# A change to a kernel

A Trainium2 kernel in Tile for eight cores. Each change is traced through the code before it is run; then its result is given, and at the end why.

## The inputs

From the reference program:

~~~python
D_MODEL = 2048
BATCH = 1
SEQ = 512
DEPTH = 1
HEAD_DIM = 128
CONV_WIDTH = D_MODEL // 2
CONV_GROUPS = CONV_WIDTH // HEAD_DIM
DIL_PAIRS = ((128, 1), (512, 4), (2048, 16))
N_DIL = len(DIL_PAIRS)
HEADS_PER_DIL = (D_MODEL // 2) // HEAD_DIM
N_PAT_HEADS = N_DIL * HEADS_PER_DIL
ATTN_OUT_WIDTH = HEADS_PER_DIL * HEAD_DIM
MIX_WIDTH = CONV_WIDTH + ATTN_OUT_WIDTH
QKV_WIDTH = N_PAT_HEADS * HEAD_DIM
PROJ_WIDTH = 3 * CONV_WIDTH + 3 * QKV_WIDTH
SPLITS = [CONV_WIDTH, 2 * CONV_WIDTH, 3 * CONV_WIDTH,
          3 * CONV_WIDTH + QKV_WIDTH, 3 * CONV_WIDTH + 2 * QKV_WIDTH]
D_FF = 256 * (-(-(8 * D_MODEL) // (3 * 256)))
N_BUCKETS = 32
MAX_DISTANCE = 2048
BLK = 128
LN_EPS = 1e-5
ALPHA = (2 * DEPTH) ** 0.25
BETA = (8 * DEPTH) ** -0.25
kernel_name = "hybrid_conv_dilated_attn_deepnorm_layer"
_drawn_inputs = setup_float32
def setup_float32(seed: int = 0) -> dict:
    key = jax.random.key(0)
    ks = jax.random.split(key, 13)
    f32 = jnp.float32
    col_scale = jnp.concatenate([
        jnp.full((CONV_WIDTH,), BETA, f32),
        jnp.ones((2 * CONV_WIDTH + 2 * QKV_WIDTH,), f32),
        jnp.full((QKV_WIDTH,), BETA, f32)])
    return {
        "x": jax.random.normal(ks[0], (BATCH, SEQ, D_MODEL), f32),
        "w_in": jax.random.normal(ks[1], (DEPTH, D_MODEL, PROJ_WIDTH), f32) * (D_MODEL ** -0.5) * col_scale,
        "conv_mix_w": jax.random.normal(ks[2], (DEPTH, 3, CONV_WIDTH), f32) * (3 ** -0.5),
        "w_out": jax.random.normal(ks[3], (DEPTH, MIX_WIDTH, D_MODEL), f32) * (MIX_WIDTH ** -0.5) * BETA,
        "ln1_g": 1.0 + 0.02 * jax.random.normal(ks[4], (DEPTH, D_MODEL), f32),
        "ln1_b": 0.02 * jax.random.normal(ks[5], (DEPTH, D_MODEL), f32),
        "w_up": jax.random.normal(ks[6], (DEPTH, D_MODEL, 2 * D_FF), f32) * (D_MODEL ** -0.5) * BETA,
        "ffn_conv_w": jax.random.normal(ks[7], (DEPTH, 3, 2 * D_FF), f32) * (3 ** -0.5),
        "ffn_conv_b": 0.02 * jax.random.normal(ks[8], (DEPTH, 2 * D_FF), f32),
        "w_down": jax.random.normal(ks[9], (DEPTH, D_FF, D_MODEL), f32) * (D_FF ** -0.5) * BETA,
        "ln2_g": 1.0 + 0.02 * jax.random.normal(ks[10], (DEPTH, D_MODEL), f32),
        "ln2_b": 0.02 * jax.random.normal(ks[11], (DEPTH, D_MODEL), f32),
        "rel_bias": 0.2 * jax.random.normal(ks[12], (N_BUCKETS, N_PAT_HEADS), f32),
    }
def setup_float32(seed=0):
    import zlib
    import numpy as np
    out = dict(_drawn_inputs(seed))
    spreads = {}
    factors = {'ln1_g': 7.775,
     'ln1_b': 7.433,
     'ffn_conv_b': 8.0,
     'ln2_g': 8.202,
     'ln2_b': 8.328,
     'rel_bias': 8.0}
    for name, (base, spread) in spreads.items():
        noise = np.random.default_rng([zlib.crc32(name.encode()), seed]).standard_normal(out[name].shape)
        drawn = base * np.exp(spread * noise) if base else spread * noise
        out[name] = __import__('jax').numpy.asarray(drawn.astype(out[name].dtype))
    for name, factor in factors.items():
        out[name] = (out[name] * factor).astype(out[name].dtype)
    return out
def setup_inputs():
    return {k: jnp.asarray(v).astype(jnp.bfloat16) for k, v in setup_float32(0).items()}
~~~

## The kernel

This version passes the check below.

~~~python
import math
import ml_dtypes
import numpy as np
import concourse.bass as bass
from concourse import mybir
ALL = [list(range(8))]
BF = mybir.dt.bfloat16
F32 = mybir.dt.float32
ALU = mybir.AluOpType
ACT = mybir.ActivationFunctionType
AX = mybir.AxisListType
D = 2048
S = 512
HALF = 256
HD = 128
DILS = (1, 4, 16)
DFF = 5632
FC = DFF // 8
KT = D // 128
ALPHA = 2.0 ** 0.25
SCALE = HD ** -0.5
EPS = 1e-5
NEG = -1e30
def input_shard_spec():
    return {}
def _bucket(dist):
    n = np.maximum(dist, 1).astype(np.float32)
    large = 16 + (np.log(n / 16) / math.log(2048 / 16) * 16).astype(np.int32)
    large = np.minimum(large, 31)
    return np.where(dist < 16, dist, large).astype(np.int32)
def _onehot():
    m = np.zeros((33, 3, 640), np.float32)
    dist = 511 - np.arange(640)
    for g, dil in enumerate(DILS):
        ok = (dist >= 0) & (dist % dil == 0) & (dist // dil <= 128)
        b = _bucket(np.clip(dist, 0, None))
        for j in range(640):
            m[b[j] if ok[j] else 32, g, j] = 1.0
    return m.astype(ml_dtypes.bfloat16)
def kernel(tc, ins, outs):
    nc = tc.nc
    out = outs[0]
    x, w_in, w_up = ins["x"], ins["w_in"], ins["w_up"]
    pid = nc.sync.partition_id()
    gpid = nc.gpsimd.partition_id()
    ET = mybir.EngineType
    SYNC = mybir.DependencyInfo(mybir.DependencyClass.Sync, mybir.DependencyReason.DATA)
    def after(later, earlier):
        tc.add_manual_dep(later.ins, earlier.ins.name, SYNC, reason="paces the weight loads")
    bf16 = ml_dtypes.bfloat16
    onehot_d = nc.inline_tensor(_onehot(), name="onehot_c")
    ident_d = nc.inline_tensor(np.eye(128).astype(bf16), name="ident_c")
    flip_d = nc.inline_tensor(np.eye(128)[::-1].copy().astype(bf16), name="flip_c")
    p = np.arange(128)
    blk = ((p[:, None] // 8) == (p[None, :] // 8)).astype(np.float32) / D
    blk_d = nc.inline_tensor(blk, name="blk_c")
    sel = np.zeros((32, 4, 128), np.float32)
    for i in range(4):
        for c in range(8):
            sel[8 * i + c, i, c::8] = 1.0
    sel_d = nc.inline_tensor(sel.astype(bf16), name="sel_c")
    scr = nc.dram_tensor("bias_scr", [3, 640], BF)
    O_WIN, O_XT, O_WUP, O_HT, O_R1, O_WOUT = 0, 49152, 65536, 110592, 126976, 143360
    O_STRIP = O_WOUT + 8192
    O_QK = O_STRIP + 3072
    O_V = O_QK + 6144
    O_CV = O_V + 3072
    O_Y = O_CV + 5152
    O_S = O_Y + 2048
    O_PART = O_S + 5120 + 2 * 2560 + 2560
    O_MISC = O_PART + 2 * 4096
    O_FF = O_QK + 1024
    O_UB = O_WOUT
    MAIN = O_MISC
    with (
        tc.sbuf_pool(name="main", bufs=1) as mp,
        tc.sbuf_pool(name="small", bufs=1) as sp,
        tc.psum_pool(name="ps", bufs=1) as pp,
        tc.manual_schedule(engines={ET.PE, ET.DVE, ET.Activation, ET.Pool, ET.SP}),
    ):
        def T(shape, dt, off, name):
            return mp.tile(shape, dt, name=name, offset=off)
        def psum(tag, shape=(128, 512), dt=F32):
            n = {"mm": 3, "s": 2, "pt": 1, "y": 1, "misc": 1}[tag]
            return pp.tile(list(shape), dt, tag=tag, bufs=n, name="ps_" + tag)
        loads = []
        def paced(dma, gate=None):
            if len(loads) >= 2:
                after(dma, loads[-2])
            if gate is not None:
                after(dma, gate)
            loads.append(dma)
        def wload(tile, base):
            return nc.sync.dma_start(
                tile,
                w_in[0, :, bass.ds(pid * 128 + base, 128)].rearrange("(k p) c -> p k c", p=128),
            )
        xs = [T([128, D], BF, O_WUP + 4096 * t, f"xs{t}") for t in range(4)]
        wq = [T([128, KT, 128], BF, O_WIN + 4096 * i, f"wq{i}") for i in range(6)]
        wv = T([128, 3, KT, 128], BF, O_WIN + 4096 * 6, "wv")
        wc = [T([128, KT, 128], BF, O_WIN + 4096 * (9 + i), f"wc{i}") for i in range(3)]
        ident = sp.tile([128, 128], BF, name="ident")
        nc.scalar.dma_start(ident[:], ident_d[:, :])
        tbl = sp.tile([33, 3], BF, name="tbl")
        nc.vector.memset(tbl[32:33, :], NEG)
        with nc.allow_non_contiguous_dma(reason="32 table entries"):
            for g in range(3):
                nc.gpsimd.dma_start(tbl[0:32, g:g + 1], ins["rel_bias"][:, bass.ds(gpid + g * 8, 1)])
        def xload(t):
            return nc.sync.dma_start(xs[t][:], x[0, t * 128:(t + 1) * 128, :])
        xload(0)
        xload(1)
        xload(2)
        dq0 = wload(wq[0][:], 3072)
        loads.append(xload(3))
        oh = T([33, 3, 640], BF, O_PART, "oh")
        nc.scalar.dma_start(oh[:], onehot_d[:, :, :])
        flip = sp.tile([128, 128], BF, name="flip")
        nc.scalar.dma_start(flip[:], flip_d[:, :])
        dq1 = wload(wq[1][:], 6144)
        after(dq1, dq0)
        loads.append(dq1)
        for g in (1, 2):
            paced(wload(wq[2 * g][:], 3072 + g * 1024))
            paced(wload(wq[2 * g + 1][:], 6144 + g * 1024))
        for g in range(3):
            paced(wload(wv[:, g], 9216 + g * 1024))
        for i in range(3):
            paced(wload(wc[i][:], 1024 * (0, 2, 1)[i]))
        blk_s = sp.tile([128, 128], F32, name="blk")
        sel_s = sp.tile([32, 4, 128], BF, name="sel")
        gbr = T([32, 256], BF, O_PART + 7680, "gbr")
        cwm = sp.tile([3, 128], BF, name="cwm")
        cwr = sp.tile([44, 128], BF, name="cwr")
        def col(tap, i):
            return 40 + tap if i == 5 else (5 * tap + i if i < 5 else 20 + 5 * tap + i - 6)
        def param_loads():
            nc.gpsimd.dma_start(blk_s[:], blk_d[:, :])
            nc.gpsimd.dma_start(sel_s[:], sel_d[:, :, :])
            for i, n in enumerate(("ln1_g", "ln1_b", "ln2_g", "ln2_b")):
                nc.gpsimd.dma_start(gbr[8 * i:8 * i + 8, :], ins[n][0, :].rearrange("(c f) -> c f", c=8))
            nc.gpsimd.dma_start(cwm[:], ins["conv_mix_w"][0, :, bass.ds(gpid * 128, 128)])
            fw, fb = ins["ffn_conv_w"], ins["ffn_conv_b"]
            for part in range(2):
                base = part * DFF
                for t in range(3):
                    nc.gpsimd.dma_start(
                        cwr[20 * part + 5 * t:20 * part + 5 * t + 5, :],
                        fw[0, t, bass.ds(gpid * FC + base, 640)].rearrange("(i c) -> i c", c=128),
                    )
                nc.gpsimd.dma_start(
                    cwr[20 * part + 15:20 * part + 20, :],
                    fb[0, bass.ds(gpid * FC + base, 640)].rearrange("(i c) -> i c", c=128),
                )
                nc.gpsimd.dma_start(
                    cwr[40:43, 64 * part:64 * part + 64], fw[0, :, bass.ds(gpid * FC + base + 640, 64)]
                )
                nc.gpsimd.dma_start(
                    cwr[43:44, 64 * part:64 * part + 64], fb[0:1, bass.ds(gpid * FC + base + 640, 64)]
                )
        wout = T([128, 2, D], BF, O_WOUT, "wout")
        for i in range(2):
            paced(nc.sync.dma_start(wout[:, i, :], ins["w_out"][0, bass.ds(pid * 128 + 1024 * i, 128), :]))
        xres = [sp.tile([128, 256], BF, name=f"xres{t}") for t in range(4)]
        for t in range(4):
            paced(nc.sync.dma_start(
                xres[t][:], x[0, bass.ds(pid * 16 + t * 128, 16), :].rearrange("p (c f) -> (p c) f", c=8)
            ))
        xT = T([128, KT, S], BF, O_XT, "xT")
        qk = [T([128, S], BF, O_QK + 1024 * i, f"qk{i}") for i in range(6)]
        def xpose(t):
            for k0, n, tag, eng in (
                (0, 8, "s", nc.vector.tensor_copy),
                (8, 5, ("pt", "misc")[t % 2], nc.scalar.copy),
                (13, 3, "s", nc.vector.tensor_copy),
            ):
                pt = psum(tag, (128, n, 128), BF)
                for j in range(n):
                    k = k0 + j
                    nc.tensor.transpose(pt[:, j, :], xs[t][:, k * 128:(k + 1) * 128], ident[:])
                eng(xT[:, k0:k0 + n, t * 128:(t + 1) * 128], pt[:])
        def evict_qk(i, ps):
            if i % 2 == 0:
                nc.scalar.mul(qk[i][:], ps[:], SCALE)
            else:
                nc.vector.tensor_copy(qk[i][:], ps[:])
        def proj_qk(i):
            ps = psum("mm")
            for k in range(KT):
                nc.tensor.matmul(ps[:], wq[i][:, k, :], xT[:, k, :], start=k == 0, stop=k == KT - 1)
            evict_qk(i, ps)
        warm = T([128, 256], BF, O_S + 7168, "warm")
        nc.vector.memset(warm[:], 0.0)
        def keep_warm(n):
            ps = psum("y", (128, 256))
            for _ in range(n):
                nc.tensor.matmul(ps[:], warm[:, 0:128], warm[:], start=True, stop=True)
        keep_warm(14)
        xpose(0)
        xpose(1)
        ps0 = psum("mm")
        def proj_q0(t):
            sl = slice(t * 128, (t + 1) * 128)
            for k in range(KT):
                nc.tensor.matmul(ps0[:, sl], wq[0][:, k, :], xT[:, k, sl], start=k == 0, stop=k == KT - 1)
        xpose(2)
        keep_warm(8)
        proj_q0(0)
        proj_q0(1)
        proj_q0(2)
        xpose(3)
        proj_q0(3)
        evict_qk(0, ps0)
        bvec = T([1, 3, 640], BF, O_PART + 3840, "bvec")
        def bias_row(g, tags):
            for hh in range(2):
                ps = psum(tags[hh], (1, 320))
                nc.tensor.matmul(ps[:], tbl[:, g:g + 1], oh[:, g, hh * 320:(hh + 1) * 320], start=True, stop=True)
                eng = (nc.vector.tensor_copy, nc.scalar.copy)[hh]
                eng(bvec[:, g, hh * 320:(hh + 1) * 320], ps[:])
        bias_row(0, ("s", "s"))
        proj_qk(1)
        bias_row(1, ("s", "s"))
        bias_row(2, ("y", "misc"))
        nc.gpsimd.dma_start(scr[:, :].unsqueeze(0), bvec[:])
        strips = T([128, 3, 512], BF, O_STRIP, "strips")
        rows = T([128, 3, 512], BF, O_S, "rows")
        nc.gpsimd.dma_start(rows[:], bass.AP(scr, 0, [[1, 128], [640, 3], [1, 512]]))
        param_loads()
        mhalf = sp.tile([128, 2], F32, name="mhalf")
        nc.gpsimd.memset(mhalf[:], -0.5)
        proj_qk(2)
        proj_qk(3)
        proj_qk(4)
        proj_qk(5)
        for g in range(3):
            ps = psum(("s", "s", "misc")[g])
            nc.tensor.matmul(ps[:], flip[:], rows[:, g, :], start=True, stop=True)
            nc.vector.tensor_copy(strips[:, g, :], ps[:])
        GB = sp.tile([128, 4, 256], BF, name="GB")
        cw = sp.tile([128, 47], F32, name="cw")
        def params():
            for i in range(2):
                ps = psum("mm")
                for j in range(2):
                    nc.tensor.matmul(
                        ps[:, 256 * j:256 * j + 256], sel_s[:, 2 * i + j, :], gbr[:], start=True, stop=True
                    )
                nc.scalar.copy(GB[:, 2 * i:2 * i + 2, :].rearrange("p a b -> p (a b)"), ps[:])
            ps = psum("misc", (128, 48), BF)
            nc.tensor.transpose(ps[:, 0:44], cwr[:], ident[0:44, 0:44])
            nc.tensor.transpose(ps[:, 44:47], cwm[:], ident[0:3, 0:3])
            nc.vector.tensor_copy(cw[:], ps[:, 0:47])
        V = T([128, 4, 384], BF, O_V, "V")
        u_sb = T([128, S], BF, O_CV, "u_sb")
        tcv = T([128, S + 8], F32, O_CV + 1024, "tcv")
        ccv = T([128, S], F32, O_CV + 1024 + 2080, "ccv")
        yT = [T([128, S], BF, O_Y + 1024 * i, f"yT{i}") for i in range(2)]
        nc.vector.memset(tcv[:, 0:2], 0.0)
        def v_tile(t):
            ps = psum("mm")
            for k in range(KT):
                nc.tensor.matmul(
                    ps[:, 0:384], xT[:, k, t * 128:(t + 1) * 128], wv[:, :, k, :], start=k == 0, stop=k == KT - 1
                )
            nc.scalar.copy(V[:, t, :], ps[:, 0:384])
        def conv(i, h):
            lo, hi = h * HALF, (h + 1) * HALF
            ps = psum("mm")
            for k in range(KT):
                nc.tensor.matmul(ps[:, 0:HALF], wc[i][:, k, :], xT[:, k, lo:hi], start=k == 0, stop=k == KT - 1)
            if i == 0:
                nc.scalar.copy(u_sb[:, lo:hi], ps[:, 0:HALF])
            elif i == 1:
                nc.vector.tensor_tensor(tcv[:, 2 + lo:2 + hi], u_sb[:, lo:hi], ps[:, 0:HALF], ALU.mult)
                c_ = ccv[:, lo:hi]
                nc.scalar.activation(c_, tcv[:, lo:hi], ACT.Identity, scale=cw[:, 44:45])
                for tap in (1, 2):
                    nc.vector.scalar_tensor_tensor(
                        c_, tcv[:, lo + tap:hi + tap], cw[:, 44 + tap:45 + tap], c_, ALU.mult, ALU.add
                    )
            else:
                nc.vector.tensor_tensor(yT[0][:, lo:hi], ccv[:, lo:hi], ps[:, 0:HALF], ALU.mult)
        att = {}
        def scores(n):
            spans, off = [], 0
            for g in range(3):
                k0 = max(0, n - 1) if g == 0 else 0
                spans.append((g, k0, off))
                off += 128 * (n + 1 - k0)
            W = off
            s_sb = T([128, 1280], F32, O_WUP + 34816 + 5120 * (n % 2), f"s_sb{n}")
            for g, k0, o in spans:
                w = 128 * (n + 1 - k0)
                ps = psum(("s", "s", "y")[g])
                nc.tensor.matmul(
                    ps[:, 0:w], qk[2 * g][:, n * 128:(n + 1) * 128], qk[2 * g + 1][:, k0 * 128:(n + 1) * 128],
                    start=True, stop=True,
                )
                nc.vector.tensor_tensor(s_sb[:, o:o + w], ps[:, 0:w], strips[:, g, 512 - w:512], ALU.add)
            st = sp.tile([128, 4], F32, tag="attst", bufs=2, name="attst")
            nc.vector.reduce_max(st[:, 0:1], s_sb[:, 0:W], axis=AX.X, negate=True)
            P = T([128, W], BF, O_S + (0, 768, 2304, 4352)[n], f"P{n}")
            nc.scalar.activation(P[:], s_sb[:, 0:W], ACT.Exp, bias=st[:, 0:1], accum_out=st[:, 1:2])
            att[n] = (P, [(g, k0 + j, o + 128 * j) for g, k0, o in spans for j in range(n + 1 - k0)], st)
        def scaleP(n):
            P, blocks, st = att[n]
            nc.vector.reciprocal(st[:, 2:3], st[:, 1:2])
            nc.vector.tensor_scalar(P[:], P[:], st[:, 2:3], None, ALU.mult)
        def probsT(n):
            P, blocks, _ = att[n]
            PT = T([128, 1280], BF, O_S + 6912 + 2560 * (n % 2), f"PT{n}")
            half = (len(blocks) + 1) // 2
            for b0, nb, tag in ((0, half, "pt"), (half, len(blocks) - half, "misc")):
                pt = psum(tag, (128, 1024), BF)
                for j in range(nb):
                    o = blocks[b0 + j][2]
                    nc.tensor.transpose(pt[:, j * 128:(j + 1) * 128], P[:, o:o + 128], ident[:])
                eng = nc.vector.tensor_copy if b0 == 0 else nc.scalar.copy
                eng(PT[:, b0 * 128:(b0 + nb) * 128], pt[:, 0:nb * 128])
            att[n] = (PT, blocks)
        def values(n):
            PT, blocks = att[n]
            py = psum("y", (128, 128))
            for i, (g, kb, o) in enumerate(blocks):
                nc.tensor.matmul(
                    py[:], V[:, kb, g * 128:(g + 1) * 128], PT[:, i * 128:(i + 1) * 128],
                    start=i == 0, stop=i == len(blocks) - 1,
                )
            nc.scalar.copy(yT[1][:, n * 128:(n + 1) * 128], py[:])
        npart = [0]
        def send_tile(cc, sem, recv, lhs, rhs, ks, t, late=False, fine=False, hook=None):
            part = T([128, 8, 256], BF, O_PART + 4096 * (npart[0] % 2), f"part{npart[0]}")
            npart[0] += 1
            inc = 0
            pss = {}
            def mms(c, idx):
                for j in idx:
                    k = ks[j]
                    nc.tensor.matmul(
                        pss[c][:], lhs(k)[:, t * 128:(t + 1) * 128], rhs(k, c), start=j == 0, stop=j == len(ks) - 1
                    )
            last = len(ks) - 1
            if late:
                for c in range(3):
                    pss[c] = psum("mm")
                    mms(c, range(last))
            for c in range(4):
                if c not in pss:
                    pss[c] = psum("mm")
                    mms(c, range(last))
                mms(c, (last,))
                ps = pss[c]
                dst = part[:, 2 * c:2 * c + 2, :].rearrange("p a b -> p (a b)")
                if fine and c == 3:
                    nc.scalar.copy(dst[:, 0:256], ps[:, 0:256])
                    nc.vector.tensor_copy(dst[:, 256:512], ps[:, 256:512])
                elif fine or c % 2 == 0:
                    nc.scalar.copy(dst, ps[:])
                else:
                    nc.vector.tensor_copy(dst, ps[:])
                if fine:
                    for e in (2 * c, 2 * c + 1):
                        inc += cc.remote_dma_broadcast_einops(
                            recv[e:128:8, :, :], part[:, e, :], remote_sem=sem, rearrange="R (S p) f -> S p R f"
                        )
                if hook is not None:
                    hook(c)
            if not fine:
                inc = cc.remote_dma_broadcast_einops(
                    recv[:], part[:], remote_sem=sem, rearrange="R (S p) c f -> S (p c) R f"
                )
            cc.wait_inc(sem, inc, acquire=[recv[:]])
        ln = {}
        stats = {}
        def norm_a(key, n, j, recv, resid, on_pe=False):
            if j == 0:
                stats[key] = sp.tile([128, 5, n], F32, tag=f"lnst{n}", bufs=2, name="lnst")
            st = stats[key]
            z = sp.tile([128, 256], F32, tag="z", bufs=4, name="z")
            zz = sp.tile([128, 256], F32, tag="zz", bufs=2, name="zz")
            if on_pe:
                ps = psum("y", (128, 256))
                for r in range(8):
                    nc.tensor.matmul(ps[:], ident[:], recv[:, r, :], start=r == 0, stop=r == 7)
                acc = ps[:]
            else:
                nc.vector.tensor_reduce(zz[:], recv[:].rearrange("p r f -> p f r"), AX.X, ALU.add)
                acc = zz[:]
            nc.vector.scalar_tensor_tensor(z[:], resid[:], ALPHA, acc, ALU.mult, ALU.add, accum_out=st[:, 0, j:j + 1])
            zq = sp.tile([128, 256], F32, tag="zq", bufs=2, name="zq")
            nc.scalar.activation(zq[:], z[:], ACT.Square, accum_out=st[:, 1, j:j + 1])
            ln[key, j] = z
        def norm_b(key, n, gi, outs_, tag="misc"):
            st = stats[key]
            pm = psum(tag, (128, 2, n))
            nc.tensor.matmul(pm[:], blk_s[:], st[:, 0:2, :], start=True, stop=True)
            nc.vector.tensor_copy(st[:, 2, :], pm[:, 0, :])
            nc.vector.tensor_tensor(st[:, 3, :], st[:, 2, :], st[:, 2, :], ALU.mult)
            nc.vector.scalar_tensor_tensor(st[:, 4, :], pm[:, 1, :], EPS, st[:, 3, :], ALU.add, ALU.subtract)
            nc.gpsimd.tensor_tensor(st[:, 4, :], st[:, 4, :], mhalf[:, 0:n], ALU.pow)
            for j in range(n):
                z = ln[key, j]
                nc.vector.scalar_tensor_tensor(z[:], z[:], st[:, 2, j:j + 1], GB[:, gi, :], ALU.subtract, ALU.mult)
            for j in range(n):
                z = ln[key, j]
                nc.vector.scalar_tensor_tensor(
                    outs_[j][:], z[:], st[:, 4, j:j + 1], GB[:, gi + 1, :], ALU.mult, ALU.add
                )
        h1 = [sp.tile([128, 256], BF, name=f"h1_{t}") for t in range(4)]
        hT = [T([128, 8, 512], BF, O_HT + 8192 * h, f"hT{h}") for h in range(2)]
        recv1 = [T([128, 8, 256], BF, O_R1 + 4096 * t, f"recv1_{t}") for t in range(4)]
        def gather_h(cc, sem, h):
            hs = sp.tile([128, 2, 8, 2, 16], BF, tag="hs", bufs=2, name="hs")
            for t in range(2):
                hh = h1[2 * h + t]
                pt = psum(("misc", "pt")[t], (128, 2, 128), BF)
                for j in range(2):
                    nc.tensor.transpose(pt[:, j, :], hh[:, j * 128:(j + 1) * 128], ident[:])
                src = pt[:].rearrange("d j (p c) -> d j c p", c=8)
                for j in range(2):
                    if t == 0:
                        nc.vector.tensor_copy(hs[:, j, :, t, :], src[:, j])
                    else:
                        nc.scalar.copy(hs[:, j, :, t, :], src[:, j])
            inc = cc.remote_dma_broadcast_einops(
                hT[h][:], hs[:].rearrange("d j c t p -> d (j c t p)"), remote_sem=sem, repeat="R p f -> S p R f"
            )
            cc.wait_inc(sem, inc, acquire=[hT[h][:]])
        wup = [T([128, 4, 2 * FC], BF, O_WUP + 11264 * q, f"wup{q}") for q in range(4)]
        wdn = T([128, 6, D], BF, O_WIN, "wdn")
        actT = T([128, 6, S], BF, O_WIN + 24576 + 32768, "actT")
        ub = T([128, 11, S + 2], BF, O_UB, "ub")
        nff = [0]
        def load_up(q, gate=None):
            rows_ = slice(q * 512, (q + 1) * 512)
            for (dst0, src0, n) in ((0, 0, 704), (768, DFF, 640), (704, DFF + 640, 64)):
                paced(nc.sync.dma_start(
                    wup[q][:, :, dst0:dst0 + n],
                    w_up[0, rows_, bass.ds(pid * FC + src0, n)].rearrange("(k p) c -> p k c", p=128),
                ), gate)
        def load_down(gate):
            for i in range(5):
                paced(nc.sync.dma_start(wdn[:, i, :], ins["w_down"][0, bass.ds(pid * FC + i * 128, 128), :]), gate)
            paced(nc.sync.dma_start(wdn[0:64, 5, :], ins["w_down"][0, bass.ds(pid * FC + 640, 64), :]), gate)
        def up_conv(i, h):
            lo, hi = h * HALF, (h + 1) * HALF
            ps = psum(("mm", "s")[nff[0] % 2])
            po = ps[:, 0:HALF].rearrange("c (t r p) -> c t r p", t=2, r=8)
            hv = hT[h][:].rearrange("d r (j c t p) -> d j c t r p", j=2, c=8, t=2)
            for kt in range(KT):
                nc.tensor.matmul(
                    po, wup[kt // 4][:, kt % 4, i * 128:(i + 1) * 128], hv[:, kt % 2, kt // 2], start=kt == 0, stop=kt == KT - 1
                )
            nc.scalar.copy(ub[:, i, 2 + lo:2 + hi], ps[:, 0:HALF])
            cv = T([128, HALF], F32, O_FF + 1024 * (nff[0] % 6), f"cv{nff[0]}")
            nff[0] += 1
            nc.scalar.activation(
                cv[:], ps[:, 0:HALF], ACT.Identity, bias=cw[:, col(3, i):col(3, i) + 1],
                scale=cw[:, col(2, i):col(2, i) + 1],
            )
            for tap in (1, 0):
                nc.vector.scalar_tensor_tensor(
                    cv[:], ub[:, i, tap + lo:tap + hi], cw[:, col(tap, i):col(tap, i) + 1], cv[:], ALU.mult, ALU.add
                )
            return cv
        pend = []
        def gate_flush():
            while pend:
                i, h, ca, cg = pend.pop()
                lo, hi = h * HALF, (h + 1) * HALF
                sg = sp.tile([128, HALF], BF, tag="sg", bufs=2, name="sg")
                if cg is None:
                    nc.scalar.activation(sg[0:64, :], ca[64:128, :], ACT.Silu)
                    nc.vector.tensor_tensor(actT[0:64, 5, lo:hi], ca[0:64, :], sg[0:64, :], ALU.mult)
                else:
                    nc.scalar.activation(sg[:], cg[:], ACT.Silu)
                    nc.vector.tensor_tensor(actT[:, i, lo:hi], ca[:], sg[:], ALU.mult)
        def up_pair(i, h):
            ca = up_conv(i, h)
            gate_flush()
            cg = None if i == 5 else up_conv(6 + i, h)
            pend.append((i, h, ca, cg))
        def store(t, fin):
            nc.sync.dma_start(
                out[0, t * 128:(t + 1) * 128, :].rearrange("(r p) (c f) -> (p c) r f", r=8, c=8), fin[:]
            )
        mix = (lambda k: yT[k], lambda k, c: wout[:, k, c * 512:(c + 1) * 512], (1, 0))
        down = (lambda k: actT[:, k, :], lambda k, c: wdn[:, k, c * 512:(c + 1) * 512], (5, 0, 1, 2, 3, 4))
        v_tile(0)
        scores(0)
        v_tile(1)
        scores(1)
        scaleP(0)
        params()
        conv(0, 0)
        nc.gpsimd.memset(wdn[64:128, 5, :], 0.0)
        probsT(0)
        scores(2)
        scaleP(1)
        conv(1, 0)
        values(0)
        probsT(1)
        conv(2, 0)
        values(1)
        scaleP(2)
        with tc.collective(
            replica_groups=ALL, shared_outs=[r[:] for r in recv1] + [hT[0][:]], sems=5
        ) as cc:
            load_up(0)
            load_up(1)
            send_tile(cc, cc.sems[0], recv1[0], *mix, 0)
            send_tile(cc, cc.sems[1], recv1[1], *mix, 1)
            scores(3)
            scaleP(3)
            for q in (2, 3):
                load_up(q, cc.last_trigger)
            v_tile(2)
            norm_a("mA", 2, 0, recv1[0], xres[0])
            norm_a("mA", 2, 1, recv1[1], xres[1])
            v_tile(3)
            probsT(2)
            conv(0, 1)
            values(2)
            probsT(3)
            norm_b("mA", 2, 0, h1[0:2], "s")
            conv(1, 1)
            values(3)
            gather_h(cc, cc.sems[4], 0)
            conv(2, 1)
            send_tile(cc, cc.sems[2], recv1[2], *mix, 2, late=True)
            send_tile(cc, cc.sems[3], recv1[3], *mix, 3)
            load_down(cc.last_trigger)
            nc.gpsimd.memset(actT[64:128, 5, :], 0.0)
            nc.vector.memset(ub[:, :, 0:2], 0.0)
            up_pair(5, 0)
            norm_a("mB", 2, 0, recv1[2], xres[2])
            up_pair(0, 0)
            norm_a("mB", 2, 1, recv1[3], xres[3])
            up_pair(1, 0)
            up_pair(2, 0)
            norm_b("mB", 2, 0, h1[2:4])
            up_pair(3, 0)
            up_pair(4, 0)
            gate_flush()
        recv3 = [T([128, 8, 256], BF, O_WIN + 24576 + 4096 * t, f"recv3_{t}") for t in range(4)]
        fin = [T([128, 8, 256], BF, O_WIN + 40960 + 4096 * t, f"fin{t}") for t in range(4)]
        h2 = [T([128, 256], BF, O_XT + 14336 + 512 * t, f"h2_{t}") for t in range(4)]
        def finish(cc, t):
            inc = cc.remote_dma_broadcast_einops(
                fin[t][:], h2[t][:], remote_sem=cc.sems[4 + t], repeat="R p f -> S p R f"
            )
            cc.wait_inc(cc.sems[4 + t], inc, acquire=[fin[t][:]])
            store(t, fin[t])
        with tc.collective(
            replica_groups=ALL, shared_outs=[r[:] for r in recv3] + [f[:] for f in fin] + [hT[1][:]], sems=9
        ) as cc:
            send_tile(cc, cc.sems[0], recv3[0], *down, 0, late=True)
            gather_h(cc, cc.sems[8], 1)
            send_tile(cc, cc.sems[1], recv3[1], *down, 1)
            up_pair(5, 1)
            norm_a("fA", 2, 0, recv3[0], h1[0])
            up_pair(0, 1)
            norm_a("fA", 2, 1, recv3[1], h1[1])
            up_pair(1, 1)
            up_pair(2, 1)
            norm_b("fA", 2, 2, h2[0:2])
            up_pair(3, 1)
            finish(cc, 0)
            finish(cc, 1)
            up_pair(4, 1)
            gate_flush()
            send_tile(cc, cc.sems[2], recv3[2], *down, 2, late=True)
            def hook(c):
                if c == 2:
                    norm_a("fC", 1, 0, recv3[2], h1[2])
            send_tile(cc, cc.sems[3], recv3[3], *down, 3, fine=True, hook=hook)
            norm_b("fC", 1, 2, h2[2:3])
            finish(cc, 2)
            norm_a("fD", 1, 0, recv3[3], h1[3], on_pe=True)
            norm_b("fD", 1, 2, h2[3:4])
            finish(cc, 3)
~~~

## The check

Each version is built for the chip and then run in the instruction-level simulator with its race detector on. The run must end, and the outputs must be finite and agree with the reference within bounds. A version can fail by a data race, a semaphore race, a deadlock, NaN or inf, wrong values, a read of memory that it has not written, or a refusal by the build. The simulator fills memory that was never written with NaN and refuses most reads of bytes that still belong to an earlier tile. Tile gives a tile its slot at its first write; tiles of one tag take their slots in the order in which the code first writes them, while other ready work may be reordered; a deadlock over slots is found when the kernel is built.

## Change 1, to the kernel above

~~~diff
--- before.py
+++ after.py
@@ -90,10 +90,12 @@
             if gate is not None:
                 after(dma, gate)
             loads.append(dma)
-        def wload(tile, base):
+        def wload(tile, base, k0=0, n=KT):
             return nc.sync.dma_start(
-                tile,
-                w_in[0, :, bass.ds(pid * 128 + base, 128)].rearrange("(k p) c -> p k c", p=128),
+                tile[:, k0:k0 + n, :],
+                w_in[0, k0 * 128:(k0 + n) * 128, bass.ds(pid * 128 + base, 128)].rearrange(
+                    "(k p) c -> p k c", p=128
+                ),
             )
         xs = [T([128, D], BF, O_WUP + 4096 * t, f"xs{t}") for t in range(4)]
         wq = [T([128, KT, 128], BF, O_WIN + 4096 * i, f"wq{i}") for i in range(6)]
@@ -108,23 +110,21 @@
                 nc.gpsimd.dma_start(tbl[0:32, g:g + 1], ins["rel_bias"][:, bass.ds(gpid + g * 8, 1)])
         def xload(t):
             return nc.sync.dma_start(xs[t][:], x[0, t * 128:(t + 1) * 128, :])
-        xload(0)
-        xload(1)
-        xload(2)
-        dq0 = wload(wq[0][:], 3072)
-        loads.append(xload(3))
+        for t in range(4):
+            xload(t)
+        for k0 in range(0, KT, 4):
+            loads.append(wload(wq[0], 3072, k0, 4))
         oh = T([33, 3, 640], BF, O_PART, "oh")
+        flip = sp.tile([128, 128], BF, name="flip")
+        for k0 in (0, 8):
+            paced(wload(wq[1], 6144, k0, 8))
         nc.scalar.dma_start(oh[:], onehot_d[:, :, :])
-        flip = sp.tile([128, 128], BF, name="flip")
         nc.scalar.dma_start(flip[:], flip_d[:, :])
-        dq1 = wload(wq[1][:], 6144)
-        after(dq1, dq0)
-        loads.append(dq1)
         for g in (1, 2):
             paced(wload(wq[2 * g][:], 3072 + g * 1024))
             paced(wload(wq[2 * g + 1][:], 6144 + g * 1024))
         for g in range(3):
-            paced(wload(wv[:, g], 9216 + g * 1024))
+            paced(wload(wv[:, g, :, :], 9216 + g * 1024))
         for i in range(3):
             paced(wload(wc[i][:], 1024 * (0, 2, 1)[i]))
         blk_s = sp.tile([128, 128], F32, name="blk")
@@ -196,21 +196,9 @@
             for _ in range(n):
                 nc.tensor.matmul(ps[:], warm[:, 0:128], warm[:], start=True, stop=True)
         keep_warm(14)
-        xpose(0)
-        xpose(1)
-        ps0 = psum("mm")
-        def proj_q0(t):
-            sl = slice(t * 128, (t + 1) * 128)
-            for k in range(KT):
-                nc.tensor.matmul(ps0[:, sl], wq[0][:, k, :], xT[:, k, sl], start=k == 0, stop=k == KT - 1)
-        xpose(2)
-        keep_warm(8)
-        proj_q0(0)
-        proj_q0(1)
-        proj_q0(2)
-        xpose(3)
-        proj_q0(3)
-        evict_qk(0, ps0)
+        for t in range(4):
+            xpose(t)
+        proj_qk(0)
         bvec = T([1, 3, 640], BF, O_PART + 3840, "bvec")
         def bias_row(g, tags):
             for hh in range(2):
@@ -329,7 +317,7 @@
                 )
             nc.scalar.copy(yT[1][:, n * 128:(n + 1) * 128], py[:])
         npart = [0]
-        def send_tile(cc, sem, recv, lhs, rhs, ks, t, late=False, fine=False, hook=None):
+        def send_tile(cc, sem, recv, lhs, rhs, ks, t, late=False, fine=False):
             part = T([128, 8, 256], BF, O_PART + 4096 * (npart[0] % 2), f"part{npart[0]}")
             npart[0] += 1
             inc = 0
@@ -350,26 +338,38 @@
                     pss[c] = psum("mm")
                     mms(c, range(last))
                 mms(c, (last,))
-                ps = pss[c]
                 dst = part[:, 2 * c:2 * c + 2, :].rearrange("p a b -> p (a b)")
-                if fine and c == 3:
-                    nc.scalar.copy(dst[:, 0:256], ps[:, 0:256])
-                    nc.vector.tensor_copy(dst[:, 256:512], ps[:, 256:512])
-                elif fine or c % 2 == 0:
-                    nc.scalar.copy(dst, ps[:])
+                if c % 2 == 0:
+                    nc.scalar.copy(dst, pss[c][:])
                 else:
-                    nc.vector.tensor_copy(dst, ps[:])
+                    nc.vector.tensor_copy(dst, pss[c][:])
                 if fine:
                     for e in (2 * c, 2 * c + 1):
                         inc += cc.remote_dma_broadcast_einops(
                             recv[e:128:8, :, :], part[:, e, :], remote_sem=sem, rearrange="R (S p) f -> S p R f"
                         )
-                if hook is not None:
-                    hook(c)
             if not fine:
                 inc = cc.remote_dma_broadcast_einops(
                     recv[:], part[:], remote_sem=sem, rearrange="R (S p) c f -> S (p c) R f"
                 )
+            cc.wait_inc(sem, inc, acquire=[recv[:]])
+        def send_last(cc, sem, recv, lhs, rhs, ks, t, hooks):
+            part = T([128, 8, 256], BF, O_PART + 4096 * (npart[0] % 2), f"part{npart[0]}")
+            npart[0] += 1
+            inc = 0
+            for e in range(8):
+                ps = psum(("mm", "s")[e % 2], (128, 256))
+                for j, k in enumerate(ks):
+                    nc.tensor.matmul(
+                        ps[:], lhs(k)[:, t * 128:(t + 1) * 128], rhs(k, e // 2)[:, 256 * (e % 2):256 * (e % 2) + 256],
+                        start=j == 0, stop=j == len(ks) - 1,
+                    )
+                nc.scalar.copy(part[:, e, :], ps[:])
+                inc += cc.remote_dma_broadcast_einops(
+                    recv[e:128:8, :, :], part[:, e, :], remote_sem=sem, rearrange="R (S p) f -> S p R f"
+                )
+                if e in hooks:
+                    hooks[e]()
             cc.wait_inc(sem, inc, acquire=[recv[:]])
         ln = {}
         stats = {}
@@ -396,7 +396,7 @@
             pm = psum(tag, (128, 2, n))
             nc.tensor.matmul(pm[:], blk_s[:], st[:, 0:2, :], start=True, stop=True)
             nc.vector.tensor_copy(st[:, 2, :], pm[:, 0, :])
-            nc.vector.tensor_tensor(st[:, 3, :], st[:, 2, :], st[:, 2, :], ALU.mult)
+            nc.vector.tensor_tensor(st[:, 3, :], st[:, 2, :], pm[:, 0, :], ALU.mult)
             nc.vector.scalar_tensor_tensor(st[:, 4, :], pm[:, 1, :], EPS, st[:, 3, :], ALU.add, ALU.subtract)
             nc.gpsimd.tensor_tensor(st[:, 4, :], st[:, 4, :], mhalf[:, 0:n], ALU.pow)
             for j in range(n):
@@ -481,9 +481,10 @@
             gate_flush()
             cg = None if i == 5 else up_conv(6 + i, h)
             pend.append((i, h, ca, cg))
-        def store(t, fin):
+        def store(t, fin, p0=0, np_=16):
+            for_out = out[0, t * 128:(t + 1) * 128, :].rearrange("(r p) (c f) -> p c r f", r=8, c=8)
             nc.sync.dma_start(
-                out[0, t * 128:(t + 1) * 128, :].rearrange("(r p) (c f) -> (p c) r f", r=8, c=8), fin[:]
+                for_out[p0:p0 + np_].rearrange("p c r f -> (p c) r f"), fin[8 * p0:8 * p0 + 8 * np_]
             )
         mix = (lambda k: yT[k], lambda k, c: wout[:, k, c * 512:(c + 1) * 512], (1, 0))
         down = (lambda k: actT[:, k, :], lambda k, c: wdn[:, k, c * 512:(c + 1) * 512], (5, 0, 1, 2, 3, 4))
@@ -511,16 +512,16 @@
             load_up(1)
             send_tile(cc, cc.sems[0], recv1[0], *mix, 0)
             send_tile(cc, cc.sems[1], recv1[1], *mix, 1)
-            scores(3)
-            scaleP(3)
             for q in (2, 3):
                 load_up(q, cc.last_trigger)
             v_tile(2)
+            probsT(2)
+            scores(3)
+            scaleP(3)
+            v_tile(3)
             norm_a("mA", 2, 0, recv1[0], xres[0])
+            conv(0, 1)
             norm_a("mA", 2, 1, recv1[1], xres[1])
-            v_tile(3)
-            probsT(2)
-            conv(0, 1)
             values(2)
             probsT(3)
             norm_b("mA", 2, 0, h1[0:2], "s")
@@ -546,17 +547,20 @@
         recv3 = [T([128, 8, 256], BF, O_WIN + 24576 + 4096 * t, f"recv3_{t}") for t in range(4)]
         fin = [T([128, 8, 256], BF, O_WIN + 40960 + 4096 * t, f"fin{t}") for t in range(4)]
         h2 = [T([128, 256], BF, O_XT + 14336 + 512 * t, f"h2_{t}") for t in range(4)]
-        def finish(cc, t):
-            inc = cc.remote_dma_broadcast_einops(
-                fin[t][:], h2[t][:], remote_sem=cc.sems[4 + t], repeat="R p f -> S p R f"
-            )
-            cc.wait_inc(cc.sems[4 + t], inc, acquire=[fin[t][:]])
-            store(t, fin[t])
+        def finish(cc, t, nparts=1):
+            n = 128 // nparts
+            for q in range(nparts):
+                f, sem = fin[t][n * q:n * q + n], cc.sems[4 + t + q]
+                inc = cc.remote_dma_broadcast_einops(
+                    f, h2[t][n * q:n * q + n, :], remote_sem=sem, repeat="R p f -> S p R f"
+                )
+                cc.wait_inc(sem, inc, acquire=[f])
+                store(t, fin[t], q * n // 8, n // 8)
         with tc.collective(
-            replica_groups=ALL, shared_outs=[r[:] for r in recv3] + [f[:] for f in fin] + [hT[1][:]], sems=9
+            replica_groups=ALL, shared_outs=[r[:] for r in recv3] + [f[:] for f in fin] + [hT[1][:]], sems=10
         ) as cc:
             send_tile(cc, cc.sems[0], recv3[0], *down, 0, late=True)
-            gather_h(cc, cc.sems[8], 1)
+            gather_h(cc, cc.sems[9], 1)
             send_tile(cc, cc.sems[1], recv3[1], *down, 1)
             up_pair(5, 1)
             norm_a("fA", 2, 0, recv3[0], h1[0])
@@ -570,13 +574,13 @@
             finish(cc, 1)
             up_pair(4, 1)
             gate_flush()
-            send_tile(cc, cc.sems[2], recv3[2], *down, 2, late=True)
-            def hook(c):
-                if c == 2:
-                    norm_a("fC", 1, 0, recv3[2], h1[2])
-            send_tile(cc, cc.sems[3], recv3[3], *down, 3, fine=True, hook=hook)
-            norm_b("fC", 1, 2, h2[2:3])
+            send_tile(cc, cc.sems[2], recv3[2], *down, 2, late=True, fine=True)
+            hooks = {
+                4: lambda: norm_a("fC", 1, 0, recv3[2], h1[2]),
+                6: lambda: norm_b("fC", 1, 2, h2[2:3]),
+            }
+            send_last(cc, cc.sems[3], recv3[3], *down, 3, hooks)
             finish(cc, 2)
             norm_a("fD", 1, 0, recv3[3], h1[3], on_pe=True)
             norm_b("fD", 1, 2, h2[3:4])
-            finish(cc, 3)
+            finish(cc, 3, 2)
~~~

### Trace

1. The hunks in order, without judgement.
   - `wload` gains `k0, n` and slices `tile[:, k0:k0 + n, :]` and the rows of `w_in`.
   - Start-up: four `xload`s; `wq[0]` in four chunks and `wq[1]` in two; `flip` is declared earlier; `wv[:, g, :, :]` replaces `wv[:, g]`.
   - `proj_q0`, `ps0` and `keep_warm(8)` go; four `xpose` calls and `proj_qk(0)` take their place. PSUM tags "s", "pt", "misc", "mm".
   - `send_tile` loses `hook` and the split copy of c == 3. New `send_last` has eight groups of 256 columns on tags "mm" and "s".
   - `norm_b` squares the mean as `st[:, 2, :]` times `pm[:, 0, :]`.
   - `store` takes a partition range; `finish` takes `nparts`.
   - First collective: `scores(3)`/`scaleP(3)` move below `load_up(2)`, `load_up(3)`, `v_tile(2)` and `probsT(2)`; `norm_a` and `conv(0, 1)` are reordered.
   - Second collective: `sems=10`, `gather_h` on sem 9, tile 2 `fine=True`, `send_last` with hooks at 4 and 6, `finish(cc, 3, 2)`.

2. `wload` chunks. `wq[0]` is [128, 16, 128]. Trips k0 = 0, 4, 8, 12 write k rows 0-3 through 12-15 from `w_in` rows 0-511 through 1536-2047. `wq[1]` takes 0-7 and 8-15. Does any k stay unwritten? No: both unions are 0-15, and the default `k0=0, n=KT` keeps the whole load for the rest. `wv[:, g, :, :]` is a [128, 16, 128] view that accepts three indices. Pacing starts with four entries in `loads`, so `loads[-2]` exists, and each edge points to an earlier DMA. This closes.

3. Start-up matmuls. `proj_qk(0)` accumulates k = 0..15 into one "mm" bank over all 512 columns, with `start=k == 0`. It replaces four groups that occupied that bank one after another. All of `xT` is written by the four `xpose` calls above: 8 + 5 + 3 = 16 k slices for each t. The "y" bank is held by `keep_warm(14)` alone and is next used by `bias_row(2, ("y", "misc"))`. No wait is orphaned by the removals. This closes.

4. `norm_b`. The new product has one SBUF input and one PSUM input. The Trainium skill's PSUM page allows a VectorE instruction at most one tensor input from PSUM, so the operand pair is legal. `pm[:, 0, :]` was written by the matmul above, and `st[:, 2, :]` is its copy, so the value is unchanged. The read-after-write on one engine gets its semaphore from Tile.

5. `send_last`. For e = 0, tag "mm", columns 0-255 of `rhs(k, 0)`; e = 3, tag "s", columns 256-511 of `rhs(k, 1)`; e = 7, tag "s", columns 256-511 of `rhs(k, 3)`. That matches `wdn` columns 256e to 256e+255. Each group has start on j == 0 and stop on j == 5, and occupies its own bank. `part7` shares its bytes with `part5`, whose broadcast comes earlier. The eight increments are summed before `wait_inc`.
   Can hook 4 hang? It reads `recv3[2]`, whose eight broadcasts on every core come in `send_tile` for tile 2, before `send_last`. No core needs another's tile 3 to reach that point. Hook 6 puts the `pow` on Pool between triggers; it depends only on tile 2's statistics. This closes.

6. `finish(cc, 3, 2)`. q = 0: `fin[3][0:64]`, sem 7; q = 1: `fin[3][64:128]`, sem 8. Tiles 0, 1, 2 use 4, 5, 6, the gather uses 9, and `send_tile`/`send_last` use 0-3. Ten distinct semaphores match `sems=10`. `store` gets p0 = 0 and 8 with np_ = 8, and therefore `fin` partitions 0-63 and 64-127. In `out` the p stride is 2048 elements and the c stride 256 with c of size 8, so `(p c)` merges at 256. This closes.

7. The reordering in the first collective. `probsT(2)` reads `P2`, which `scaleP(2)` finished before the collective. `PT2` takes `PT0`'s bytes, last read in `values(0)`. `values(2)` reads V blocks 0-2, with `v_tile(2)` ahead of it. These close.
   Next, the bytes of `s_sb3`: `T([128, 1280], F32, O_WUP + 34816 + 5120 * (n % 2), f"s_sb{n}")`. For n = 3 the offset is O_WUP + 39936 and the size is 1280 × 4 = 5120, so it spans O_WUP + 39936 to 45056.
   `wup[3]` is `T([128, 4, 2 * FC], BF, O_WUP + 11264 * q, ...)`: it spans O_WUP + 33792 to 45056. `s_sb3` lies wholly inside `wup[3]`.

8. Which tile is first in the code? The old order was `scores(3)`, `scaleP(3)`, then `load_up(3, ...)`. There `s_sb3` was dead after the Exp activation before `wup[3]` was first written. The new order is `for q in (2, 3): load_up(q, cc.last_trigger)`, `v_tile(2)`, `probsT(2)`, `scores(3)`. Now `wup[3]` is written first, and the first write of `s_sb3` comes while `wup[3]` is live.
   When is `wup[3]` released? Its readers are the matmuls `wup[kt // 4][:, kt % 4, ...]` for kt = 12..15 in every `up_conv`, from `up_pair(5, 0)` to `up_pair(4, 1)` in the second collective. A Tile release depends on all accessors, so it follows `up_pair(4, 1)`.

9. Is there a cycle? The DVE add `nc.vector.tensor_tensor(s_sb[:, o:o + w], ...)` of `scores(3)` needs `wup[3]` released. That release needs the PE matmuls of `up_pair(4, 1)`. Those need `hT[1]`, hence `gather_h(cc, cc.sems[9], 1)`, hence `norm_b("mB", ...)` on DVE, which the manual schedule puts behind the blocked add. PE also issues the `scores(3)` matmuls and `probsT(3)` earlier, and `yT[1]` columns for n = 3 need `P3`. The cycle closes on itself.

10. Could the two take their slots the other way? They carry different names, so the tag order does not bind them, and `load_up(3)` is gated on `cc.last_trigger` and paced behind `load_up(2)`. If `s_sb3` were placed first, the load would merely wait for the Exp, and all would be well. But the manual schedule lists SP and DVE in written order, with the load written ahead of `scores(3)`. How the builder orders two such queues is not printed. If instead only raw byte overlaps were ordered, the scores would overwrite loaded weights, and every `up_conv` would read them as weights. Of the three readings, the wait for the live tile is the one that fits the release rule.

11. Weighing. Steps 2 to 6 close. The one fault is `s_sb3` inside the live `wup[3]`. In written order it makes the score add wait for a release that depends on the scores themselves, a cycle over slots that the build finds. Wrong values or a read of another tile's bytes are less likely forms of the same fault. The forecast is a deadlock.

Verdict before the run: it deadlocks (chance of passing: 17 in 100).

### Result

The version deadlocked.

~~~text
concourse.bass_interp.DeadlockException: Deadlock detected!
Tile ps_y_804 (needed by I-805, InstMatmult from kernel.py::314) is waiting for a slot of tag 'y' of pool 'ps' (bufs=1); all of that tag's slots are held by ps_y_746.
Tile s_sb3_739 (needed by I-742, InstTensorTensor from kernel.py::288) is waiting for a slot of tag 'offset=105472 bytes=5120 bufs=1 align_bytes=32' of pool 'main' (bufs=1); live tiles on the bytes of that tag's free slots: wup3_465.
If the tiles on a line above must be live at the same time, raise bufs= for their tag or give some of them another tag.
If tiles on the same bytes must be live at the same time, give one of them other bytes, for example with offset= or a larger ring window.
Core 0, ins I-745, InstTensorTensor from kernel.py::288 deadlocked waiting for instruction I-742, InstTensorTensor from kernel.py::288 to start in instruction I-745
Core 0, ins I-748, InstTensorTensor from kernel.py::288 deadlocked waiting for instruction I-745, InstTensorTensor from kernel.py::288 to start in instruction I-748
Core 0, ins I-750, InstTensorReduce from kernel.py::290 deadlocked waiting for instruction I-742, InstTensorTensor from kernel.py::288 to complete in instruction I-750
Core 0, ins I-750, InstTensorReduce from kernel.py::290 deadlocked waiting for instruction I-748, InstTensorTensor from kernel.py::288 to complete in instruction I-750
Core 0, ins I-752, InstActivation from kernel.py::292 deadlocked waiting for instruction I-742, InstTensorTensor from kernel.py::288 to complete in instruction I-752
Core 0, ins I-752, InstActivation from kernel.py::292 deadlocked waiting for instruction I-748, InstTensorTensor from kernel.py::288 to complete in instruction I-752
Core 0, ins I-752, InstActivation from kernel.py::292 deadlocked waiting for instruction I-750, InstTensorReduce from kernel.py::290 to complete in instruction I-752
Core 0, ins I-753, InstReciprocal from kernel.py::29
~~~

## Trying a fix

Steps 7 to 9 found this fault. `s_sb3_739`, needed by the DVE add I-742, waits for bytes held live by `wup3_465`; the size 5120 matches step 7. The held `ps_y_746` that blocks `ps_y_804` belongs to the same stalled scores. Only the written order needs mending.

~~~diff
--- before.py
+++ after.py
@@ -513,10 +513,10 @@
             send_tile(cc, cc.sems[0], recv1[0], *mix, 0)
             send_tile(cc, cc.sems[1], recv1[1], *mix, 1)
-            for q in (2, 3):
-                load_up(q, cc.last_trigger)
             v_tile(2)
             probsT(2)
             scores(3)
             scaleP(3)
+            for q in (2, 3):
+                load_up(q, cc.last_trigger)
             v_tile(3)
             norm_a("mA", 2, 0, recv1[0], xres[0])
~~~

`s_sb3` is now written and read before `wup[3]`, so the load waits only for the Exp of `scores(3)`. The new order of `probsT(2)` and `scores(3)` stays, and `cc.last_trigger` is still the send of tile 1. The moved loads bring no new count and no new bytes. The risk left is a second fault in the 64-partition broadcasts of `finish(cc, 3, 2)` or in `send_last`, which the build had not reached; both close on recount. Chance of passing: 85 in 100.

The patched version passed the check.

The run confirms that with `wup[3]` written after `scores(3)` the build finds no cycle and the outputs agree; the patched version was not run on a chip. The patch cures the fault and gives up only the written place of the two loads ahead of the scores. "waits only for the Exp" is false: the gate and pacing hold it too. `load_up(2, ...)` could have stayed, as `wup[2]` ends below the scratch.

## Why change 1 failed

Tiles placed by offset that share bytes take them in the program order of their first writes, and each waits for the last use of the earlier one. The change writes `wup[3]` first, so the first add of `scores(3)` waits until the last `up_conv` has read the weights, and that work needs results which stand behind this add in the DVE order. Before the change, `scores(3)` and `scaleP(3)` stood above the loop over q = 2, 3, so only the load waited, for scratch that was soon dead.

On a chip. The build stops while the instructions are being ordered, so no program exists and nothing reaches a chip.

The trace in hindsight. The forecast was right. Steps 7 to 9 decided it: the byte ranges, the inverted order of first writes, and the path from the weights' last readers back to the blocked DVE add.

Step 10 left open whether `s_sb3` might be placed first or raw overlap might be allowed; the message settles both, naming the weight tile as live on the bytes. Different names give the two tiles no freedom here, since tiles that overlap by offset keep the program order of their first writes. Steps 2 to 6 are supported by the patched version, which keeps all those hunks, though no run tested any of them alone. Step 7 passes over `s_sb2`, at O_WUP + 34816 to 39936, which also lies inside `wup[3]`; its scores come before the first collective, so it is written first in both orders.

To carry over. When a reordering swaps the first writes of two tiles placed by offset, add up both byte ranges and check whether they overlap and which tile is now written first. Follow the last use of that tile back, through data and through engine order, to see whether it depends on the first write of the other.
